# A change to a kernel

A Trainium2 kernel in Tile. Each change is traced through the code before it is run; then its result is given, and at the end why.

## The inputs

From the reference program:

~~~python
D_MODEL = 1024
BATCH = 1
SEQ = 256
DEPTH = 2
CTX_LEN = 256
GRID_W = 64
N_MOD = 9
D_FF = 2816
NORM_EPS = 1e-6
RWKV_HEAD = 64
D_RWKV = 3 * D_MODEL // 4
RWKV_HEADS = D_RWKV // RWKV_HEAD
DECAY_RANK = 64
ICLR_RANK = 64
GATE_RANK = 128
DECAY_SCALE = 0.606531
GN_EPS = 64e-5
D_FOURIER = D_MODEL // 4
FOURIER_GROUPS = 4
FOURIER_GROUP = D_FOURIER // FOURIER_GROUPS
D_A_IN = 3 * D_RWKV + DECAY_RANK + ICLR_RANK + GATE_RANK
D_EVEN_IN = D_A_IN + D_FOURIER
D_MIX_EVEN = D_RWKV + D_FOURIER
D_CONV = 3 * D_MODEL // 4
CONV_WIDTH = 31
POOL_WIDTHS = (2, 4, 8, 16)
D_POOL = D_MODEL // 4
POOL_GROUP = D_POOL // len(POOL_WIDTHS)
D_ODD_IN = 2 * D_CONV + D_POOL
D_MIX_ODD = D_CONV + D_POOL
kernel_name = 'hybrid_rwkv7_fnet_conformer_pool_dit'
_drawn_inputs = setup_inputs
def setup_inputs(seed: int = 0) -> dict:
    key = jax.random.key(seed)
    ks = iter(jax.random.split(key, 40))
    nrm = lambda shape, scale: scale * jax.random.normal(next(ks), shape, jnp.float32)
    ne, no = (DEPTH + 1) // 2, DEPTH // 2
    D = D_MODEL
    return {
        'x': nrm((BATCH, SEQ, D), 1.0),
        'c': nrm((BATCH, D), 1.0),
        'ctx': nrm((BATCH, CTX_LEN, D), 1.0),
        'c_ctx': nrm((D,), 1.0),
        'ada_w': nrm((DEPTH, D, N_MOD * D), 0.5 * D ** -0.5),
        'ada_b': nrm((DEPTH, N_MOD * D), 0.02),
        'norm_g': 1.0 + nrm((DEPTH, 3, D), 0.05),
        'ffn1_w_gu': nrm((DEPTH, D, 2 * D_FF), D ** -0.5),
        'ffn1_w_down': nrm((DEPTH, D_FF, D), D_FF ** -0.5),
        'ffn2_w_gu': nrm((DEPTH, D, 2 * D_FF), D ** -0.5),
        'ffn2_w_down': nrm((DEPTH, D_FF, D), D_FF ** -0.5),
        'e_w_in': nrm((ne, D, D_EVEN_IN), D ** -0.5),
        'e_mu': jax.random.uniform(next(ks), (ne, D_A_IN), jnp.float32),
        'e_w0': -1.0 + nrm((ne, 2, D_RWKV), 0.5),
        'e_w_up': nrm((ne, 2, DECAY_RANK, D_RWKV), DECAY_RANK ** -0.5),
        'e_a0': nrm((ne, 2, D_RWKV), 0.5),
        'e_a_up': nrm((ne, 2, ICLR_RANK, D_RWKV), ICLR_RANK ** -0.5),
        'e_g_up': nrm((ne, GATE_RANK, D_RWKV), GATE_RANK ** -0.5),
        'e_k_k': 1.0 + nrm((ne, D_RWKV), 0.1),
        'e_k_a': 1.0 + nrm((ne, D_RWKV), 0.1),
        'e_r_k': nrm((ne, D_RWKV), 0.1),
        'e_gn_w': 1.0 + nrm((ne, D_RWKV), 0.05),
        'e_gn_b': nrm((ne, D_RWKV), 0.02),
        'e_w_out': nrm((ne, D_MIX_EVEN, D), D_MIX_EVEN ** -0.5),
        'o_w_in': nrm((no, D, D_ODD_IN), D ** -0.5),
        'o_conv_w': nrm((no, CONV_WIDTH, D_CONV), CONV_WIDTH ** -0.5),
        'o_conv_b': nrm((no, D_CONV), 0.02),
        'o_cnorm_g': 1.0 + nrm((no, D_CONV), 0.05),
        'o_pool_w': nrm((no, len(POOL_WIDTHS), POOL_GROUP, POOL_GROUP), POOL_GROUP ** -0.5),
        'o_pool_scale': 1.0 + nrm((no, D_POOL), 0.1),
        'o_w_out': nrm((no, D_MIX_ODD, D), D_MIX_ODD ** -0.5),
        'final_g': 1.0 + nrm((D,), 0.05),
    }
def setup_inputs(seed=0):
    import zlib
    import numpy as np
    out = dict(_drawn_inputs(seed))
    spreads = {}
    factors = {'ctx': 4.215,
     'c_ctx': 6.139,
     'e_k_k': 7.934,
     'e_k_a': 2.699,
     'e_gn_w': 8.0,
     'e_gn_b': 31.376,
     'o_conv_b': 8.0,
     'o_cnorm_g': 6.484,
     'o_pool_scale': 4.614}
    for name, (base, spread) in spreads.items():
        noise = np.random.default_rng([zlib.crc32(name.encode()), seed]).standard_normal(out[name].shape)
        drawn = base * np.exp(spread * noise) if base else spread * noise
        out[name] = __import__('jax').numpy.asarray(drawn.astype(out[name].dtype))
    for name, factor in factors.items():
        out[name] = (out[name] * factor).astype(out[name].dtype)
    return out
~~~

## The kernel

This version passes the check below. Parts that the changes do not touch are left out, as marked.

~~~python
from contextlib import ExitStack
import numpy as np
import concourse.bass as bass
from concourse import mybir
F32 = mybir.dt.float32
F32R = mybir.dt.float32r
AF = mybir.ActivationFunctionType
ALU = mybir.AluOpType
AX = mybir.AxisListType
P = 128
D = 1024
KT = D // P
T = 256
DFF = 2816
FT = DFF // P
HF = FT // 2
NORM_EPS = 1e-6
CW = 64
NCH = T // CW
DR = 768
NP = DR // P
DECAY = 0.606531
GN_EPS = 64e-5
CONV = 31
C_IDENT, C_ONES, C_BD, C_HSEL, C_MASK, C_COEF, C_END = 0, 128, 256, 384, 416, 544, 544 + 8 * 65
def constants():
    c = np.zeros((P, C_END), np.float32)
    c[:, C_IDENT:C_IDENT + P] = np.eye(P, dtype=np.float32)
    c[:, C_ONES:C_ONES + P] = 1.0
    half = np.arange(P) // CW
    c[:, C_BD:C_BD + P] = half[:, None] == half[None, :]
    c[:, C_HSEL:C_HSEL + 2] = half[:, None] == np.arange(2)[None, :]
    s, t = np.arange(P) % CW, np.arange(CW)
    c[:, C_MASK:C_MASK + CW] = s[:, None] < t[None, :]
    c[:, C_MASK + CW:C_MASK + 2 * CW] = s[:, None] <= t[None, :]
    c[:, C_COEF:] = np.arange(8 * (CW + 1)) % (CW + 1) > 0
    return c
def dft():
    a = 2.0 * np.pi * np.outer(np.arange(CW), np.arange(CW)) / CW
    b = 2.0 * np.pi * np.outer(np.arange(T), np.arange(T)) / T
    z = np.zeros((P, 256 + 4 * T))
    for g in range(2):
        r = slice(g * CW, g * CW + CW)
        z[r, g * CW:g * CW + CW] = np.cos(a) / P
        z[r, P + g * CW:P + g * CW + CW] = np.sin(a) / P
    for i in range(2):
        z[:, 256 + i * T:256 + i * T + T] = np.cos(b[i * P:i * P + P])
        z[:, 256 + (2 + i) * T:256 + (2 + i) * T + T] = -np.sin(b[i * P:i * P + P])
    return z.astype(np.float32)
def pool_counts():
    t = np.arange(T)
    z = np.zeros((P, 2, T), np.float32)
    for g, w in enumerate((2, 4, 8, 16)):
        n = np.minimum(t + w - 1 - w // 2, T - 1) - np.maximum(t - w // 2, 0) + 1
        z[g % 2 * CW:g % 2 * CW + CW, g // 2, :] = 1.0 / n
    return z
def win_order():
    o = [18]
    for j in range(NP):
        o += [NP + j, 2 * NP + j, j]
    return o + [19, 20, 21]
def lay_out(a):
    def cols(v):
        return v.reshape(-1, P).T
    def tile_in(w):
        k, n = w.shape
        return w.reshape(k // P, P, n // P, P).transpose(2, 1, 0, 3)
    def tile_gu(w):
        return w.reshape(KT, P, 2, FT, P).transpose(3, 2, 1, 0, 4)
    def tile_down(w):
        return w.reshape(FT, P, KT, P).transpose(2, 1, 0, 3)
    d = {}
    d["tok"] = np.concatenate([a["x"][0], a["ctx"][0]], 0).T.reshape(KT, P, 2 * T).transpose(1, 0, 2)
# ... lines 74 to 89 left out
    up = np.concatenate([a["e_w_up"][0], a["e_a_up"][0]], 1)
    d["up"] = up.reshape(2, P, NP, P).transpose(2, 1, 0, 3)
    d["gup"] = a["e_g_up"][0].reshape(P, NP, P).transpose(1, 0, 2)
    es = [a["e_mu"][0], a["e_w0"][0].reshape(-1), a["e_a0"][0].reshape(-1)]
    es += [a["e_" + n][0] for n in ("k_k", "k_a", "r_k", "gn_w", "gn_b")]
    oo = [q for j in range(NP) for q in (j, NP + j)] + [12, 13]
    d["owin"] = tile_in(a["o_w_in"][0])[oo]
    d["owout"] = tile_in(a["o_w_out"][0])
    d["convw"] = a["o_conv_w"][0].T.reshape(NP, P, CONV).transpose(1, 0, 2)
    d["osmall"] = np.concatenate([cols(a["o_" + n][0]) for n in ("conv_b", "cnorm_g", "pool_scale")], 1)
    bw = np.zeros((2, P, P), np.float32)
# ... lines 101 to 105 left out
    d["esmall"] = np.concatenate([cols(v) for v in es], 1)
    return {k: np.ascontiguousarray(v) for k, v in d.items()}
class Net:
    def __init__(self, ctx, tc, ins, out):
        self.tc, self.nc, self.ins, self.out, self.ctx = tc, tc.nc, ins, out, ctx
        nc = self.nc
        pool = lambda name, bufs, **k: ctx.enter_context(tc.tile_pool(name=name, bufs=bufs, **k))
        self.keep = pool("keep", 1)
        self.wp = pool("wp", 2)
        self.ps = pool("ps", 2, space=bass.MemoryType.PSUM)
        self.n = 0
        self.cst = self.keep.tile([P, C_END], F32, name="cst")
# ... lines 118 to 120 left out
        self.small = self.keep.tile([P, ins["small"].shape[1]], F32, name="smallc")
        nc.gpsimd.dma_start(self.small, ins["small"])
        self.mhalf = self.keep.tile([P, 8], F32, name="mhalf")
        nc.vector.memset(self.mhalf, -0.5)
        self.jobs = []
    def nm(self, s):
        self.n += 1
        return f"{s}_{self.n}"
    def tmp(self, shape, tag, bufs=2):
        return self.keep.tile(shape, F32, tag=tag, name=self.nm(tag), bufs=bufs)
    def bank(self, tag, bufs=None):
        return self.ps.tile([P, 512], F32, tag=tag, name=self.nm(tag), **({"bufs": bufs} if bufs else {}))
    def weight(self, src):
        nc = self.nc
        k = src.shape[1]
        raw = self.wp.tile([P, KT, P], F32, tag="wraw", name=self.nm("wraw"), bufs=4)
        hi = self.hp.tile([P, KT, P], F32R, tag="whi", name=self.nm("whi"), bufs=2)
        lo = self.hp.tile([P, KT, P], F32R, tag="wlo", name=self.nm("wlo"), bufs=2)
        nc.sync.dma_start(raw[:, :k, :], src)
        with self.tc.high_priority():
            nc.scalar.copy(hi[:, :k, :], raw[:, :k, :])
            nc.vector.tensor_tensor(out=lo[:, :k, :], in0=raw[:, :k, :], in1=hi[:, :k, :].bitcast(F32), op=ALU.subtract)
        return hi, lo
    def mm3(self, ps, wh, wl, xh, xl, start, stop):
        mm = self.nc.tensor.matmul
        mm(ps, lhsT=wh, rhs=xh, start=start, stop=False)
        mm(ps, lhsT=wh, rhs=xl, start=False, stop=False)
        mm(ps, lhsT=wl, rhs=xh, start=False, stop=stop)
    def ada_setup(self):
        nc, ins = self.nc, self.ins
        cc = self.keep.tile([P, KT, 2], F32, name="ccol")
        nc.sync.dma_start(cc, ins["ccol"])
        self.cs = self.keep.tile([P, KT, 32], F32, name="ccs")
        nc.vector.memset(self.cs, 0.0)
        nc.scalar.activation(self.cs[:, :, 0:2], cc, AF.Silu)
        self.mod = {}
        for l, v in ((0, 0), (0, 1), (1, 0)):
            self.mod[l, v] = self.keep.tile([P, 72], F32, name=f"mod{l}{v}")
    def ada_first(self, b):
        nc = self.nc
        r = self.ap.tile([P, KT, 256], F32, tag="ada0", name=self.nm("ada0"), bufs=3)
        nc.sync.dma_start(r, self.ins["ada0"][b])
        ps = self.bank("misc")
# ... lines 164 to 167 left out
        sb = self.ap.tile([P, 256], F32, tag="ada1", name=self.nm("ada1"), bufs=2)
# ... lines 169 to 175 left out
    def ada_rows(self, pool, vecs):
        nc = self.nc
        self.ap = pool
        self.cb = {}
        for v in vecs:
            b = pool.tile([P, D], F32, name=self.nm("cb"))
            nc.gpsimd.dma_start(b, self.ins["crow"][v:v + 1, :].to_broadcast((P, D)))
            nc.scalar.activation(b, b, AF.Silu)
            self.cb[v] = b
    def ada_job(self, l, blk, vecs):
        nc = self.nc
        w = self.ap.tile([P, D], F32, tag="adaw", name=self.nm("adaw"), bufs=3)
        nc.gpsimd.dma_start(w, self.ins["adat"][l, blk])
        for v in vecs:
            junk = self.ap.tile([P, D], F32, tag="adaj", name=self.nm("adaj"), bufs=1)
            nc.vector.scalar_tensor_tensor(out=junk, in0=w, scalar=1.0, in1=self.cb[v], op0=ALU.mult,
                                           op1=ALU.mult, accum_out=self.mod[l, v][:, blk:blk + 1])
    def run_jobs(self, n):
        for _ in range(n):
            if self.jobs:
                self.jobs.pop(0)()
    def modcol(self, l, v, m, scale=None, g=None):
        nc = self.nc
        c = self.keep.tile([P, KT], F32, name=self.nm(f"mc{l}{v}{m}"))
        nc.vector.tensor_tensor(out=c, in0=self.mod[l, v][:, m * KT:(m + 1) * KT],
                                in1=self.small[:, (l * 9 + m) * KT:(l * 9 + m + 1) * KT], op=ALU.add)
        if scale is not None:
            nc.vector.tensor_scalar_mul(c, c, scale)
        if g is not None:
            nc.vector.scalar_tensor_tensor(out=c, in0=c, scalar=1.0, in1=g, op0=ALU.add, op1=ALU.mult)
        return c
    def normg(self, l, i):
        o = 144 + (l * 3 + i) * KT
        return self.small[:, o:o + KT]
    def stat(self, acc, hk, v, first):
        nc = self.nc
        s = acc[:, v * T:v * T + T]
        if first:
            nc.scalar.activation(s, hk, AF.Square)
            return
        sq = self.tmp([P, T], "sq")
        nc.scalar.activation(sq, hk, AF.Square)
        nc.vector.tensor_tensor(out=s, in0=s, in1=sq, op=ALU.add)
    def rstd(self, acc, n, dim, eps):
# ... lines 220 to 231 left out
        for i in range(m):
            nc.tensor.matmul(r[:, i * P:(i + 1) * P], lhsT=rs[:, i:i + 1].to_broadcast([P, P]),
                             rhs=self.ident, start=True, stop=True)
        return r
    def split(self, x, hi, lo):
        self.nc.scalar.copy(hi, x)
        self.nc.vector.tensor_tensor(out=lo, in0=x, in1=hi.bitcast(F32), op=ALU.subtract)
    def modulate(self, h, acc, ab, yh, yl, hp):
        nc = self.nc
        n = len(h) * T
        r = self.rstd(acc, n, D, NORM_EPS)
        for k in range(KT):
            t = hp.tile([P, n], F32, tag="hn", name=self.nm("hn"), bufs=2)
            for v in range(len(h)):
                s = slice(v * T, v * T + T)
                nc.vector.tensor_tensor(out=t[:, s], in0=h[v][:, k, :], in1=r[:, s], op=ALU.mult)
                nc.scalar.activation(t[:, s], t[:, s], AF.Identity, scale=ab[v][0][:, k:k + 1],
                                     bias=ab[v][1][:, k:k + 1])
            self.split(t[:, :n], yh[:, k, :n], yl[:, k, :n])
    def update(self, h, k, ps, gate, acc, last=True):
        nc = self.nc
        for v in range(len(h)):
            nc.vector.scalar_tensor_tensor(out=h[v][:, k, :], in0=ps[:, v * T:v * T + T],
                                           scalar=gate[v][:, k:k + 1], in1=h[v][:, k, :],
                                           op0=ALU.mult, op1=ALU.add)
            if last:
                self.stat(acc, h[v][:, k, :], v, k == 0)
    def ffn(self, w, h, yh, yl, gate, acc, hp, jobs):
# ... lines 260 to 262 left out
        for q, (f0, f1) in enumerate(parts):
            hh = hp.tile([P, KT, n], F32R, tag="hh", name=self.nm("hh"), bufs=1 if n > T else 3)
            hl = hp.tile([P, KT, n], F32R, tag="hl", name=self.nm("hl"), bufs=1 if n > T else 3)
            for f in range(f0, f1):
                self.run_jobs(jobs)
                pp = []
                for j in range(2):
                    wh, wl = self.weight(self.ins["gu"][w, f, j])
                    ps = self.bank("gu", 4)
                    for k in range(KT):
                        self.mm3(ps[:, :n], wh[:, k, :], wl[:, k, :], yh[:, k, :n], yl[:, k, :n],
                                 k == 0, k == KT - 1)
                    pp.append(ps)
                sg = hp.tile([P, n], F32, tag="sg", name=self.nm("sg"), bufs=2)
                nc.scalar.activation(sg, pp[0][:, :n], AF.Silu)
                hd = hp.tile([P, n], F32, tag="hd", name=self.nm("hd"), bufs=2)
                nc.vector.tensor_tensor(out=hd, in0=sg, in1=pp[1][:, :n], op=ALU.mult)
                self.split(hd, hh[:, f - f0, :], hl[:, f - f0, :])
            if n > T:
                self.down(w, h, gate, acc, [(f0, f1, hh, hl)], q == len(parts) - 1, jobs)
            else:
                parts_done = (parts_done if q else []) + [(f0, f1, hh, hl)]
        if n == T:
            self.down(w, h, gate, acc, parts_done, True, jobs)
    def down(self, w, h, gate, acc, parts, last, jobs):
        n = len(h) * T
        for k in range(KT):
            self.run_jobs(jobs)
            ps = self.bank("down", 2)
            for f0, f1, hh, hl in parts:
                wh, wl = self.weight(self.ins["down"][w, k][:, f0:f1, :])
                for f in range(f1 - f0):
                    self.mm3(ps[:, :n], wh[:, f, :], wl[:, f, :], hh[:, f, :], hl[:, f, :],
                             f0 + f == parts[0][0], f0 + f == parts[-1][1] - 1)
            self.update(h, k, ps, gate, acc, last)
    def even_params(self, mp):
        nc, ins = self.nc, self.ins
        self.mp = mp
        one = lambda shape, name: mp.tile(shape, F32, name=name)
        es = one([P, 74], "es")
        nc.sync.dma_start(es, ins["esmall"])
        self.mu_om, self.mu_hm = one([P, 20], "mu_om"), one([P, 20], "mu_hm")
        nc.vector.tensor_scalar(out=self.mu_om, in0=es[:, 0:20], scalar1=-1.0, scalar2=1.0, op0=ALU.mult, op1=ALU.add)
        nc.vector.tensor_scalar_mul(self.mu_hm, es[:, 0:20], 0.5)
        wa0 = one([P, 24], "wa0")
        nc.vector.tensor_scalar_mul(wa0, es[:, 20:44], 0.5)
        self.w0h, self.a0h = wa0[:, 0:12], wa0[:, 12:24]
        self.kk_c, ka_c, self.rk_c, self.gw_c, self.gb_c = (es[:, 44 + 6 * i:50 + 6 * i] for i in range(5))
        self.ka2, self.kab = one([P, NP], "ka2"), one([P, NP], "kab")
        nc.vector.tensor_scalar_mul(self.ka2, ka_c, 0.5)
        nc.vector.tensor_scalar(out=self.kab, in0=ka_c, scalar1=-0.5, scalar2=1.0, op0=ALU.mult, op1=ALU.add)
        self.hsel = self.cst[:, C_HSEL:C_HSEL + 32]
        self.bd = self.cst[:, C_BD:C_BD + P]
    def even_in(self, i, n, yh, yl):
        wh, wl = self.weight(self.ins["win"][i])
        ps = self.bank("down", 2)
        for k in range(KT):
            self.mm3(ps[:, :n], wh[:, k, :], wl[:, k, :], yh[:, k, :n], yl[:, k, :n], k == 0, k == KT - 1)
        return ps
    def shift(self, m, ps, z):
        nc, mp = self.nc, self.mp
        ns = z.shape[1]
        zp = mp.tile([P, 2, T + 2], F32, tag="zp", name=self.nm("zp"), bufs=1)
        nc.gpsimd.memset(zp[:, :ns, 0:T + 2:T + 1], 0.0)
        p3 = ps.rearrange("p (s t) -> p s t", s=2)[:, :ns, :]
        nc.scalar.copy(zp[:, :ns, 1:T + 1], p3)
        nc.scalar.activation(z, p3, AF.Copy, scale=self.mu_om[:, m:m + 1])
        s = self.f512()[:, :ns * T].rearrange("p (s t) -> p s t", s=ns)
        nc.vector.tensor_tensor(out=s, in0=zp[:, :ns, 0:T], in1=zp[:, :ns, 2:T + 2], op=ALU.add)
        nc.vector.scalar_tensor_tensor(out=z, in0=s, scalar=self.mu_hm[:, m:m + 1], in1=z, op0=ALU.mult, op1=ALU.add)
        return z
    def f512(self):
        return self.mp.tile([P, 512], F32, tag="f512", name=self.nm("f512"), bufs=4)
    def group(self, g, pool):
        t = lambda shape, tag, n=4: [pool.tile(shape, F32, tag=tag, name=self.nm(tag), bufs=n) for _ in range(n)]
        return {"g": g, "bk": t([P, 8, P], "bk"), "ar": t([P, NCH, 2, CW], "ar"), "ac": t([P, NCH, CW], "ac"),
                "A": t([P, 32, CW], "A", 1)[0], "v": [None] * 4, "bonus": [],
                "pc": self.mp.tile([P, 4, 8], F32, tag="pc", name=self.nm("pc"), bufs=2)}
    def project(self, w, h, o, gate, acc, hp):
        oh = hp.tile([P, KT, T], F32R, name=self.nm("oh"))
        ol = hp.tile([P, KT, T], F32R, name=self.nm("ol"))
        for k in range(KT):
            self.split(o[:, k, :], oh[:, k, :], ol[:, k, :])
        for k in range(KT):
            wh, wl = self.weight(self.ins[w][k])
            ps = self.bank("down", 2)
            for q in range(KT):
                self.mm3(ps[:, :T], wh[:, q, :], wl[:, q, :], oh[:, q, :], ol[:, q, :], q == 0, q == KT - 1)
            self.update(h, k, ps, gate, acc)
    def features(self, G, j, wa, kz, vz, rz):
        nc, mp, ins = self.nc, self.mp, self.ins
        c = lambda t: t[:, j:j + 1]
        up = mp.tile([P, 2, P], F32, tag="up", name=self.nm("up"), bufs=2)
# ... lines 356 to 358 left out
        ps = self.bank("misc")
# ... lines 360 to 363 left out
        for i in range(4):
            nc.tensor.transpose(pt[:, 32 * i:32 * i + 32], sb[0:32, P * i:P * i + P], self.ident[0:32, 0:32])
        mx = mp.tile([P, 4, 2], F32, tag="mx", name=self.nm("mx"), bufs=2)
        nc.vector.tensor_scalar_max(mx, pt[:, 0:128].rearrange("p (i q) -> p i q", i=4)[:, :, 0:2], 1e-24)
        inv = mp.tile([P, 4, 2], F32, tag="inv", name=self.nm("inv"), bufs=2)
        nc.gpsimd.tensor_tensor(out=inv, in0=mx, in1=self.mhalf.rearrange("p (i q) -> p i q", i=4), op=ALU.pow)
        pb = self.bank("misc")
        self.spread(pb, inv, 4)
        kk = mp.tile([P, 2, T], F32, tag="kk", name=self.nm("kk"), bufs=1)
        nc.vector.scalar_tensor_tensor(out=kk, in0=kz, scalar=c(self.kk_c),
                                       in1=pb.rearrange("p (s t) -> p s t", s=2), op0=ALU.mult, op1=ALU.mult)
        ms = []
        for d in range(2):
            x = (j % 2) * 2 + d
            rev = (lambda t: t[..., ::-1]) if d else (lambda t: t)
            ch = lambda t: t.rearrange("p s (c t) -> p s c t", c=NCH)
            pw, pa = self.bank("misc"), self.bank("misc")
            nc.tensor.matmul(pw, lhsT=up[0:64, d, :], rhs=wa[0:64].rearrange("p s t -> p (s t)"), start=True, stop=True)
            nc.tensor.matmul(pa, lhsT=up[64:128, d, :], rhs=wa[64:128].rearrange("p s t -> p (s t)"), start=True, stop=True)
            th, ath = self.f512(), self.f512()
            r3 = lambda t: t.rearrange("p (s t) -> p s t", s=2)
            q = d * NP + j
            nc.scalar.activation(rev(r3(th)), r3(pw), AF.Tanh, scale=0.5, bias=self.w0h[:, q:q + 1])
            nc.scalar.activation(rev(r3(ath)), r3(pa), AF.Tanh, scale=0.5, bias=self.a0h[:, q:q + 1])
            f = mp.tile([P, 8, CW + 1], F32, tag="ff", name=self.nm("ff"), bufs=1)
# ... lines 389 to 394 left out
            em = mp.tile([P, 8, CW + 1], F32, tag="em", name=self.nm("em"), bufs=1)
            ep = mp.tile([P, 8, CW + 1], F32, tag="ep", name=self.nm("ep"), bufs=1)
# ... lines 397 to 405 left out
            m1 = mp.tile([P, 2, T], F32, tag="m1", name=self.nm("m1"), bufs=2)
            nc.gpsimd.tensor_scalar(out=m1, in0=r3(ath), scalar1=c(self.ka2), scalar2=c(self.kab), op0=ALU.mult, op1=ALU.add)
            ms.append(m1)
            kd = self.f512()
            nc.gpsimd.tensor_tensor(out=r3(kd), in0=m1, in1=rev(kz), op=ALU.mult)
            nc.vector.tensor_tensor(out=bk[:, :, CW:], in0=c8(kd), in1=ep[:, :, 1:], op=ALU.mult)
            kr = ch(rev(kk))
            nc.gpsimd.tensor_tensor(out=G["ar"][x][:, :, 0, :], in0=kr[:, 0], in1=em[:, 0:NCH, 0:CW], op=ALU.mult)
            nc.gpsimd.tensor_tensor(out=G["ac"][x], in0=kr[:, 1], in1=em[:, NCH:, 0:CW], op=ALU.mult)
            nc.vector.tensor_tensor(out=G["ar"][x][:, :, 1, :], in0=ch(rev(rz))[:, 0], in1=em[:, 0:NCH, 1:], op=ALU.mult)
            G["v"][x] = vz
        t1, t2 = self.f512()[:, :T], self.f512()[:, :T]
        nc.gpsimd.tensor_tensor(out=t1, in0=ms[0][:, 0, :], in1=ms[1][:, 0, ::-1], op=ALU.add)
        nc.vector.scalar_tensor_tensor(out=t2, in0=rz[:, 0, :], scalar=c(self.rk_c), in1=kz[:, 0, :], op0=ALU.mult, op1=ALU.mult)
        nc.gpsimd.tensor_tensor(out=t1, in0=t1, in1=t2, op=ALU.mult)
        pc = self.bank("misc")
        nc.tensor.matmul(pc[:, :T], lhsT=self.bd, rhs=t1, start=True, stop=True)
        bonus = mp.tile([P, T], F32, tag="bonus", name=self.nm("bonus"), bufs=2)
        nc.vector.tensor_tensor(out=bonus, in0=pc[:, :T], in1=vz[:, 0, :], op=ALU.mult)
        G["bonus"].append(bonus)
    def spread(self, pb, v, n):
        for i in range(n):
            for q in range(2):
                self.nc.tensor.matmul(pb[64 * q:64 * q + 64, P * i:P * i + P], lhsT=v[:, i, q:q + 1].to_broadcast([P, CW]),
                                      rhs=self.ident, start=True, stop=True, tile_position=(0, 64 * q))
    def inverse(self, G):
        nc, mp = self.nc, self.mp
        mm = nc.tensor.matmul
        A = G["A"]
        for x in range(4):
            ps = self.bank("gu", 4)
            p3 = ps.rearrange("p (u t) -> p u t", u=8)
            for c in range(8):
                for hd in range(2):
                    r = slice(64 * hd, 64 * hd + 64)
                    an = G["ar"][x][r, c, 0, :] if c < NCH else G["ac"][x][r, c - NCH, :]
                    an = an.rearrange("p (b t) -> p b t", b=2)
                    for b in range(2):
                        o = 64 * hd + 32 * b
                        mm(p3[o:o + 32, c, :], lhsT=G["bk"][x][r, c, 32 * b:32 * b + 32],
                           rhs=an if b == 0 else an[:, ::-1, :], start=True, stop=True, tile_position=(64 * hd, o))
            nc.scalar.copy(A[:, 8 * x:8 * x + 8, :], p3)
        Y = mp.tile([P, 32, 32], F32, tag="Y", name=self.nm("Y"), bufs=1)
        Z = mp.tile([P, 32, 32], F32, tag="Z", name=self.nm("Z"), bufs=1)
        flat = lambda t: t.rearrange("p a b -> p (a b)")
        nc.vector.transpose(flat(Y), A[:, :, 0:32].rearrange("p u t -> p t u"))
        nc.scalar.activation(flat(Z), flat(Y), AF.Copy, scale=-1.0)
        nc.gpsimd.affine_select(out=flat(Z), in_=flat(Z), compare_op=ALU.is_gt, fill=0.0, base=0,
                                pattern=[[1, 32], [-1, 32]], channel_multiplier=0)
        nc.gpsimd.memset(flat(Z)[:, 0:1024:33], 1.0)
        for s in range(1, 31):
            n = 31 - s
            t = mp.tile([P, 256], F32, tag="sub", name=self.nm("sub"), bufs=1)
            t3 = t[:, :n * s].rearrange("p (a b) -> p a b", a=n)
            nc.vector.tensor_tensor(out=t3, in0=Y[:, s + 1:, s:s + 1].to_broadcast([P, n, s]),
                                    in1=Z[:, s:s + 1, 0:s].to_broadcast([P, n, s]), op=ALU.mult)
            nc.vector.tensor_tensor(out=Z[:, s + 1:, 0:s], in0=Z[:, s + 1:, 0:s], in1=t3, op=ALU.subtract)
        F = A
        Dt = mp.tile([P, 32, 32], F32, tag="Y", name=self.nm("Dt"), bufs=1)
        nc.vector.transpose(F[:, :, 0:32].rearrange("p u t -> p t u"), flat(Z))
        for hd in range(2):
            o = 64 * hd + 32
            nc.scalar.copy(F[o:o + 32, :, 32:], F[o:o + 32, :, 0:32])
            nc.gpsimd.memset(F[o:o + 32, :, 0:32], 0.0)
        nc.vector.transpose(Dt.rearrange("p u t -> p t u"), Z.rearrange("p t j -> p j t"))
        R1 = mp.tile([P, 32, 32], F32, tag="Z", name=self.nm("R1"), bufs=1)
        for i in range(2):
            ps = self.bank("gu", 4)
            p3 = ps.rearrange("p (u t) -> p u t", u=16)
            for u in range(16):
                for hd in range(2):
                    o = 64 * hd
                    mm(p3[o + 32:o + 64, u, :], lhsT=A[o:o + 32, 16 * i + u, 32:64], rhs=Dt[o:o + 32, 16 * i + u, :],
                       start=True, stop=True, tile_position=(o, o + 32))
            for hd in range(2):
                o = 64 * hd + 32
                nc.scalar.copy(R1[o:o + 32, 16 * i:16 * i + 16, :], p3[o:o + 32])
        for i in range(2):
            ps = self.bank("gu", 4)
            p3 = ps.rearrange("p (u t) -> p u t", u=16)
            for u in range(16):
                for hd in range(2):
                    o = 64 * hd
                    mm(p3[o:o + 32, u, :], lhsT=R1[o + 32:o + 64, 16 * i + u, :], rhs=F[o + 32:o + 64, 16 * i + u, 32:64],
                       start=True, stop=True, tile_position=(o + 32, o))
            for hd in range(2):
                o = 64 * hd
                nc.scalar.activation(F[o:o + 32, 16 * i:16 * i + 16, 32:64], p3[o:o + 32], AF.Copy, scale=-1.0)
        G["F"] = F
    def chain(self, G, mp):
        nc = self.nc
        mm = nc.tensor.matmul
        mask = self.cst[:, C_MASK:C_MASK + P]
        Ys = mp.tile([P, 4, NCH, CW], F32, tag="ys", name=self.nm("ys"), bufs=1)
        X = None
        F = G["F"].rearrange("p (x c) t -> p x c t", x=4)
        for step in range(8):
            s, c = (1, step) if step < 4 else (0, step - 4)
            ch = s * 4 + c
            UV = mp.tile([P, 4, 2, CW], F32, tag="UV", name=self.nm("UV"), bufs=2)
            ps = self.bank("gu", 4)
            p4 = ps.rearrange("p (x h i) -> p x h i", x=4, h=2)
            for x in range(4):
                v = G["v"][x][:, s, :]
                if x % 2:
                    vr = mp.tile([P, CW], F32, tag="vr", name=self.nm("vr"), bufs=2)
                    nc.gpsimd.tensor_copy(vr, v[:, ::-1][:, c * CW:c * CW + CW])
                else:
                    vr = v[:, c * CW:c * CW + CW]
                mm(ps[64:128, x * P:x * P + P], lhsT=vr, rhs=self.ident, start=True, stop=True, tile_position=(0, 64))
            nc.scalar.copy(UV[64:128], p4[64:128])
            BK = mp.tile([P, 4, P], F32, tag="BK", name=self.nm("BK"), bufs=2)
# ... lines 518 to 522 left out
            RG = mp.tile([P, 2, 4, P], F32, tag="RG", name=self.nm("RG"), bufs=2)
            for hd in range(2):
                r = slice(64 * hd, 64 * hd + 64)
                ps = self.bank("gu", 4)
                if s:
# ... lines 528 to 531 left out
                    nc.vector.tensor_tensor(out=RG[64:128, hd, :, 0:CW], in0=p3,
                                            in1=mask[64:128, 0:CW].unsqueeze(1).to_broadcast([64, 4, CW]), op=ALU.mult)
                else:
                    p3 = ps.rearrange("p (x t) -> p x t", x=4)
                    for x in range(4):
# ... lines 537 to 546 left out
            RH = mp.tile([P, 4, CW], F32, tag="RH", name=self.nm("RH"), bufs=2)
            nc.scalar.copy(RH, p3)
            if X is not None:
                ps = self.bank("down", 2)
                p3 = ps[:, :T].rearrange("p (x i) -> p x i", x=4)
                for x in range(4):
                    for hd in range(2):
                        o = 64 * hd
                        a = G["ac"][x][o:o + 64, c, :] if s else G["ar"][x][o:o + 64, c, 0, :]
                        mm(p3[o:o + 64, x, :], lhsT=a, rhs=X[o:o + 64, x, :], start=True, stop=True, tile_position=(o, o))
                nc.vector.tensor_tensor(out=RH, in0=p3, in1=RH, op=ALU.add)
# ... lines 558 to 566 left out
            if s == 0:
                ps = self.bank("gu", 4)
                p3 = ps[:, :T].rearrange("p (x i) -> p x i", x=4)
                for x in range(4):
                    rv = (lambda t: t[:, ::-1]) if x % 2 else (lambda t: t)
                    for hd in range(2):
                        o = 64 * hd
# ... lines 574 to 579 left out
            if step < 7:
# ... lines 581 to 585 left out
                        mm(p3[o:o + 64, x, :], lhsT=BK[:, x, o:o + 64], rhs=UV[:, x, hd, :], start=True, stop=True,
                           tile_position=(0, o))
                Xn = mp.tile([P, 4, CW], F32, tag="X", name=self.nm("X"), bufs=2)
                pcb = G["pc"][:, :, ch:ch + 1].to_broadcast([P, 4, CW])
                if X is None:
                    nc.vector.tensor_tensor(out=Xn, in0=p3, in1=pcb, op=ALU.mult)
                else:
                    xs = mp.tile([P, 4, CW], F32, tag="xs", name=self.nm("xs"), bufs=1)
                    nc.vector.tensor_tensor(out=xs, in0=p3, in1=X, op=ALU.add)
                    nc.vector.tensor_tensor(out=Xn, in0=xs, in1=pcb, op=ALU.mult)
                X = Xn
        done = []
        for q in range(2):
            y = mp.tile([P, T], F32, tag="yy", name=self.nm("yy"), bufs=2)
            nc.gpsimd.tensor_tensor(out=y.rearrange("p (c t) -> p c t", c=NCH), in0=Ys[:, 2 * q], in1=Ys[:, 2 * q + 1], op=ALU.add)
            done.append((2 * G["g"] + q, y, G["bonus"][q]))
        return done
    def rwkv_out(self, j, y, bonus, gs):
        nc, mp = self.nc, self.mp
        gup = mp.tile([P, P], F32, tag="gup", name=self.nm("gup"), bufs=2)
        nc.sync.dma_start(gup, self.ins["gup"][j])
        pm = self.bank("misc")
        nc.tensor.matmul(pm[:, :T], lhsT=self.bd, rhs=y, start=True, stop=True)
        yc = self.f512()[:, :T]
        nc.vector.scalar_tensor_tensor(out=yc, in0=pm[:, :T], scalar=-1.0 / CW, in1=y, op0=ALU.mult, op1=ALU.add)
        sq = self.f512()
        nc.scalar.activation(sq[:, :T], yc, AF.Square)
        ps = self.bank("misc")
        nc.tensor.matmul(ps[0:32, :T], lhsT=self.hsel, rhs=sq[:, :T], start=True, stop=True)
        sb = self.f512()
        nc.scalar.copy(sb[0:32, :T], ps[0:32, :T])
        pt = self.bank("misc")
        for i in range(2):
            nc.tensor.transpose(pt[:, 32 * i:32 * i + 32], sb[0:32, P * i:P * i + P], self.ident[0:32, 0:32])
        mx = mp.tile([P, 4, 2], F32, tag="mx", name=self.nm("mx"), bufs=2)
        nc.vector.tensor_scalar(out=mx[:, 0:2, :], in0=pt[:, 0:64].rearrange("p (i q) -> p i q", i=2)[:, :, 0:2],
                                scalar1=1.0 / CW, scalar2=GN_EPS, op0=ALU.mult, op1=ALU.add)
        inv = mp.tile([P, 4, 2], F32, tag="inv", name=self.nm("inv"), bufs=2)
        nc.gpsimd.tensor_tensor(out=inv[:, 0:2, :], in0=mx[:, 0:2, :],
                                in1=self.mhalf[:, 0:4].rearrange("p (i q) -> p i q", i=2), op=ALU.pow)
        pb = self.bank("misc")
        self.spread(pb, inv, 2)
        nc.vector.tensor_tensor(out=yc, in0=yc, in1=pb[:, :T], op=ALU.mult)
        nc.scalar.activation(yc, yc, AF.Identity, scale=self.gw_c[:, j:j + 1], bias=self.gb_c[:, j:j + 1])
        nc.gpsimd.tensor_tensor(out=yc, in0=yc, in1=bonus, op=ALU.add)
        pg = self.bank("misc")
        nc.tensor.matmul(pg[:, :T], lhsT=gup, rhs=gs, start=True, stop=True)
        nc.vector.tensor_tensor(out=self.o[:, j, :], in0=yc, in1=pg[:, :T], op=ALU.mult)
    def fourier(self, i, u, ft):
        nc, mp = self.nc, self.mp
# ... lines 636 to 642 left out
        for n in range(2):
            for m in range(2):
                nc.tensor.matmul(po[:, :T], lhsT=cs[:, n * T + m * P:n * T + m * P + P],
                                 rhs=ft[:, 256 + (2 * m + n) * T:256 + (2 * m + n) * T + T], start=q == 0, stop=q == 3)
                q += 1
        nc.vector.tensor_copy(self.o[:, NP + i, :], po[:, :T])
    def odd(self, yh, yl, o, mp):
        nc, ins = self.nc, self.ins
        os_ = mp.tile([P, 14], F32, name="osmall")
        nc.sync.dma_start(os_, ins["osmall"])
        cw = mp.tile([P, NP, CONV], F32, name="convw")
        nc.sync.dma_start(cw, ins["convw"])
        nc.vector.tensor_scalar_mul(cw, cw, 0.5)
        pw = mp.tile([P, 2, P], F32, name="poolw")
        nc.sync.dma_start(pw, ins["poolw"])
        pcnt = mp.tile([P, 2, T], F32, name="poolc")
        nc.sync.dma_start(pcnt, ins["poolc"])
        acc = mp.tile([P, T], F32, name="oacc")
        def win(i):
            wh, wl = self.weight(ins["owin"][i])
            ps = self.bank("down", 2)
            for k in range(KT):
                self.mm3(ps[:, :T], wh[:, k, :], wl[:, k, :], yh[:, k, :], yl[:, k, :], k == 0, k == KT - 1)
            return ps
        half = CONV // 2
        for j in range(NP):
            pa, pb = win(2 * j), win(2 * j + 1)
            th = mp.tile([P, T], F32, tag="oth", name=self.nm("oth"), bufs=2)
            nc.scalar.activation(th, pb[:, :T], AF.Tanh, scale=0.5)
            u = mp.tile([P, T + 2 * half], F32, tag="ou", name=self.nm("ou"), bufs=2)
# ... lines 673 to 683 left out
        for i in range(2):
            ps = win(2 * NP + i)
            pad = 16
            q = mp.tile([P, T + 2 * pad], F32, tag="oq", name=self.nm("oq"), bufs=1)
            nc.gpsimd.memset(q, 0.0)
            nc.scalar.copy(q[:, pad:pad + T], ps[:, :T])
            sm = mp.tile([P, T], F32, tag="osum", name=self.nm("osum"), bufs=1)
            cur, lo, n = q, 0, T + 2 * pad
            for lev in range(2 * i + 2):
                sh = 1 if lev == 0 else 1 << (lev - 1)
                back, fwd = (1, 0) if lev == 0 else (sh, sh)
                nxt = mp.tile([P, T + 2 * pad], F32, tag=f"os{lev}", name=self.nm("os"), bufs=1)
                a, b = lo + back, n - fwd
                nc.vector.tensor_tensor(out=nxt[:, a:b], in0=cur[:, a - back:b - back], in1=cur[:, a + fwd:b + fwd], op=ALU.add)
                cur, lo, n = nxt, a, b
                if lev >= 2 * i:
                    r = slice(64 * (lev - 2 * i), 64 * (lev - 2 * i) + 64)
                    nc.vector.tensor_tensor(out=sm[r], in0=nxt[r, pad:pad + T], in1=pcnt[r, i, :], op=ALU.mult)
            nc.vector.tensor_tensor(out=sm, in0=sm, in1=q[:, pad:pad + T], op=ALU.subtract)
            pp = self.bank("misc")
            nc.tensor.matmul(pp[:, :T], lhsT=pw[:, i, :], rhs=sm, start=True, stop=True)
            nc.scalar.activation(o[:, NP + i, :], pp[:, :T], AF.Copy, scale=os_[:, 12 + i:13 + i])
        r = self.rstd(acc, T, DR, NORM_EPS)
        for j in range(NP):
            nc.vector.tensor_tensor(out=o[:, j, :], in0=o[:, j, :], in1=r[:, :T], op=ALU.mult)
            nc.scalar.activation(o[:, j, :], o[:, j, :], AF.Silu, scale=os_[:, 6 + j:7 + j])
def body(tc, ins, out, upto=None):
    with ExitStack() as ctx:
        nc = tc.nc
        net = Net(ctx, tc, ins, out)
        net.ada_setup()
        spill = tc.dram_tile([P, KT, T], F32, name="spill")
        acc = net.keep.tile([P, 2 * T], F32, name="acc")
        with ExitStack() as yp:
            with tc.tile_pool(name="hc", bufs=1, side="right") as hcp:
                hc = hcp.tile([P, KT, T], F32, name="hctx")
                hl = hcp.tile([P, KT, T], F32, name="hlat")
                nc.gpsimd.dma_start(hl, ins["tok"][:, :, :T])
# ... lines 722 to 726 left out
                with tc.tile_pool(name="f1", bufs=1) as fp:
                    net.hp = fp
                    net.ada_rows(fp, (0, 1))
                    for b in range(KT):
                        net.ada_first(b)
                    ab = [(net.modcol(0, v, 1, g=net.normg(0, 0)), net.modcol(0, v, 0)) for v in range(2)]
                    net.jobs = [lambda m=m, k=k: net.ada_job(0, m * KT + k, (0, 1) if m < 5 else (0,))
                                for m in range(2, 9) for k in range(KT)]
                    yh = fp.tile([P, KT, 2 * T], F32R, name="yh")
                    yl = fp.tile([P, KT, 2 * T], F32R, name="yl")
# ... lines 737 to 741 left out
                if upto == "f1":
                    nc.sync.dma_start(out[:, :, :T], hl)
                    nc.sync.dma_start(out[:, :, T:], hc)
                    return
                ab = [(net.modcol(0, v, 4, g=net.normg(0, 1)), net.modcol(0, v, 3)) for v in range(2)]
                ypool = yp.enter_context(tc.tile_pool(name="ey", bufs=1))
                yh = ypool.tile([P, KT, 2 * T], F32R, name="eyh")
                yl = ypool.tile([P, KT, 2 * T], F32R, name="eyl")
                nc.gpsimd.dma_start(spill, hl)
                net.modulate(h, acc, ab, yh, yl, hcp)
            op = ctx.enter_context(ExitStack())
            ob = op.enter_context(tc.tile_pool(name="ob", bufs=1, side="right")).tile([P, KT, T], F32, name="ob")
            net.o = ob
            mx = op.enter_context(ExitStack())
            zp = mx.enter_context(tc.tile_pool(name="zz", bufs=1, side="right"))
            mp = mx.enter_context(tc.tile_pool(name="mix", bufs=1, side="right"))
            net.even_params(mp)
            net.hp = ypool
            order = win_order()
            z, G = {}, {}
            for i, m in enumerate(order):
                n = 1 if m < NP or m > 18 else 2
                ps = net.even_in(i, n * T, yh, yl)
                z[m] = zp.tile([P, n, T], F32, name=f"z{m}")
                if m < 20:
                    net.shift(m, ps, z[m])
                else:
                    nc.scalar.copy(z[m][:, 0, :], ps[:, :T])
                if m == 18:
                    nc.scalar.activation(z[m][0:64], z[m][0:64], AF.Tanh)
                if m == 19:
                    gs = z[m][:, 0, :]
                    nc.scalar.activation(gs, gs, AF.Tanh, scale=0.5)
                    nc.vector.tensor_scalar(out=gs, in0=gs, scalar1=0.5, scalar2=0.5, op0=ALU.mult, op1=ALU.add)
                if m in (0, 1):
                    if m == 0:
                        G[0] = net.group(0, mp)
                    net.features(G[0], m, z[18], z[NP + m], z[2 * NP + m], z[m])
                    if m == 1:
                        net.inverse(G[0])
        with tc.tile_pool(name="late", bufs=1) as lp:
            for g in range(3):
                if g:
                    for j in (2 * g, 2 * g + 1):
                        net.features(G[g], j, z[18], z[NP + j], z[2 * NP + j], z[j])
                    net.inverse(G[g])
                if g + 1 < 3:
                    G[g + 1] = net.group(g + 1, lp if g == 0 else mp)
                for j, y, bonus in net.chain(G[g], lp):
                    net.rwkv_out(j, y, bonus, gs)
            ft = lp.tile([P, 32 * CW], F32, tag="A", name="dftc", bufs=1)[:, :256 + 4 * T]
            nc.sync.dma_start(ft, ins["dft"])
            for i in range(2):
                net.fourier(i, z[20 + i][:, 0, :], ft)
        mx.close()
        hl = ctx.enter_context(tc.tile_pool(name="hl2", bufs=1)).tile([P, KT, T], F32, name="hlat2")
        nc.sync.dma_start(hl, spill)
        h = [hl]
        with tc.tile_pool(name="wo", bufs=1) as wo:
            net.hp = wo
            net.project("wout", h, ob, [net.modcol(0, 0, 5)], acc, wo)
        op.close()
        if upto == "h0_mix":
            nc.sync.dma_start(out, hl)
            return
        def half_ffn(l, i, w, jobs):
            o = 3 * (i // 2) * 2
            with tc.tile_pool(name=f"f{l}{i}", bufs=1) as fp:
                net.hp = fp
                net.ada_rows(fp, (0,))
                ab = [(net.modcol(l, 0, o + 1, g=net.normg(l, i)), net.modcol(l, 0, o))]
                yh = fp.tile([P, KT, T], F32R, name=f"yh{l}{i}")
                yl = fp.tile([P, KT, T], F32R, name=f"yl{l}{i}")
                net.modulate(h, acc, ab, yh, yl, fp)
                net.run_jobs(8)
                gate = [net.modcol(l, 0, o + 2, scale=0.5)]
                net.ffn(w, h, yh, yl, gate, acc, fp, jobs)
        net.jobs = [lambda m=m, k=k: net.ada_job(1, m * KT + k, (0,)) for m in range(9) for k in range(KT)]
        half_ffn(0, 2, 1, 1)
        if upto == "h0_f2":
            nc.sync.dma_start(out, hl)
            return
        half_ffn(1, 0, 2, 2)
        if upto == "h1_f1":
            nc.sync.dma_start(out, hl)
            return
        with tc.tile_pool(name="odd", bufs=1) as mp:
            net.hp = mp
            ab = [(net.modcol(1, 0, 4, g=net.normg(1, 1)), net.modcol(1, 0, 3))]
            yh, yl = mp.tile([P, KT, T], F32R, name="yho"), mp.tile([P, KT, T], F32R, name="ylo")
            net.modulate(h, acc, ab, yh, yl, mp)
            ob = mp.tile([P, KT, T], F32, name="oo")
            net.odd(yh, yl, ob, mp)
            net.project("owout", h, ob, [net.modcol(1, 0, 5)], acc, mp)
        if upto == "h1_mix":
            nc.sync.dma_start(out, hl)
            return
        half_ffn(1, 2, 3, 1)
        if upto == "h1_f2":
            nc.sync.dma_start(out, hl)
            return
        with tc.tile_pool(name="fin", bufs=1) as fp:
            r = net.rstd(acc, T, D, NORM_EPS)
            fg = net.small[:, 192:192 + KT]
            ot = fp.tile([P, KT, T], F32, name="ot")
# ... lines 847 to 851 left out
def kernel(**inputs):
# ... lines 853 to 857 left out
    ins = {k: nc.dram_tensor(f"in_{k}_dram", v.shape, mybir.dt.from_np(v.dtype), kind="ExternalInput").ap()
           for k, v in laid.items()}
    out = nc.dram_tensor("out_0_dram", (P, KT, T), F32, kind="ExternalOutput").ap()
# ... lines 861 to 863 left out
    o = r.results[0]["out_0_dram"]
    return np.ascontiguousarray(o.transpose(2, 1, 0).reshape(1, T, D))
~~~

## The check

Each version is built for the chip and then run in the instruction-level simulator with its race detector on. The run must end, and the outputs must be finite and agree with the reference within bounds. A version can fail by a data race, a semaphore race, a deadlock, NaN or inf, wrong values, a read of memory that it has not written, or a refusal by the build. The simulator fills memory that was never written with NaN and refuses most reads of bytes that still belong to an earlier tile. Tile gives a tile its slot at its first write; tiles of one tag take their slots in the order in which the code first writes them, while other ready work may be reordered; a deadlock over slots is found when the kernel is built.

## Change 1, to the kernel above

~~~diff
--- before.py
+++ after.py
@@ -336,7 +336,7 @@
     def group(self, g, pool):
         t = lambda shape, tag, n=4: [pool.tile(shape, F32, tag=tag, name=self.nm(tag), bufs=n) for _ in range(n)]
         return {"g": g, "bk": t([P, 8, P], "bk"), "ar": t([P, NCH, 2, CW], "ar"), "ac": t([P, NCH, CW], "ac"),
-                "A": t([P, 32, CW], "A", 1)[0], "v": [None] * 4, "bonus": [],
+                "A": t([P, 32, CW], "A", 1)[0], "v": [None] * 4, "bonus": [], "y": [],
                 "pc": self.mp.tile([P, 4, 8], F32, tag="pc", name=self.nm("pc"), bufs=2)}
     def project(self, w, h, o, gate, acc, hp):
         oh = hp.tile([P, KT, T], F32R, name=self.nm("oh"))
@@ -372,6 +372,7 @@
         kk = mp.tile([P, 2, T], F32, tag="kk", name=self.nm("kk"), bufs=1)
         nc.vector.scalar_tensor_tensor(out=kk, in0=kz, scalar=c(self.kk_c),
                                        in1=pb.rearrange("p (s t) -> p s t", s=2), op0=ALU.mult, op1=ALU.mult)
+        yield
         ms = []
         for d in range(2):
             x = (j % 2) * 2 + d
@@ -414,6 +415,7 @@
             nc.gpsimd.tensor_tensor(out=G["ac"][x], in0=kr[:, 1], in1=em[:, NCH:, 0:CW], op=ALU.mult)
             nc.vector.tensor_tensor(out=G["ar"][x][:, :, 1, :], in0=ch(rev(rz))[:, 0], in1=em[:, 0:NCH, 1:], op=ALU.mult)
             G["v"][x] = vz
+            yield
         t1, t2 = self.f512()[:, :T], self.f512()[:, :T]
         nc.gpsimd.tensor_tensor(out=t1, in0=ms[0][:, 0, :], in1=ms[1][:, 0, ::-1], op=ALU.add)
         nc.vector.scalar_tensor_tensor(out=t2, in0=rz[:, 0, :], scalar=c(self.rk_c), in1=kz[:, 0, :], op0=ALU.mult, op1=ALU.mult)
@@ -423,6 +425,7 @@
         bonus = mp.tile([P, T], F32, tag="bonus", name=self.nm("bonus"), bufs=2)
         nc.vector.tensor_tensor(out=bonus, in0=pc[:, :T], in1=vz[:, 0, :], op=ALU.mult)
         G["bonus"].append(bonus)
+        yield
     def spread(self, pb, v, n):
         for i in range(n):
             for q in range(2):
@@ -445,6 +448,7 @@
                         mm(p3[o:o + 32, c, :], lhsT=G["bk"][x][r, c, 32 * b:32 * b + 32],
                            rhs=an if b == 0 else an[:, ::-1, :], start=True, stop=True, tile_position=(64 * hd, o))
             nc.scalar.copy(A[:, 8 * x:8 * x + 8, :], p3)
+            yield
         Y = mp.tile([P, 32, 32], F32, tag="Y", name=self.nm("Y"), bufs=1)
         Z = mp.tile([P, 32, 32], F32, tag="Z", name=self.nm("Z"), bufs=1)
         flat = lambda t: t.rearrange("p a b -> p (a b)")
@@ -460,6 +464,8 @@
             nc.vector.tensor_tensor(out=t3, in0=Y[:, s + 1:, s:s + 1].to_broadcast([P, n, s]),
                                     in1=Z[:, s:s + 1, 0:s].to_broadcast([P, n, s]), op=ALU.mult)
             nc.vector.tensor_tensor(out=Z[:, s + 1:, 0:s], in0=Z[:, s + 1:, 0:s], in1=t3, op=ALU.subtract)
+            if s % 6 == 0:
+                yield
         F = A
         Dt = mp.tile([P, 32, 32], F32, tag="Y", name=self.nm("Dt"), bufs=1)
         nc.vector.transpose(F[:, :, 0:32].rearrange("p u t -> p t u"), flat(Z))
@@ -468,6 +474,7 @@
             nc.scalar.copy(F[o:o + 32, :, 32:], F[o:o + 32, :, 0:32])
             nc.gpsimd.memset(F[o:o + 32, :, 0:32], 0.0)
         nc.vector.transpose(Dt.rearrange("p u t -> p t u"), Z.rearrange("p t j -> p j t"))
+        yield
         R1 = mp.tile([P, 32, 32], F32, tag="Z", name=self.nm("R1"), bufs=1)
         for i in range(2):
             ps = self.bank("gu", 4)
@@ -492,6 +499,7 @@
                 o = 64 * hd
                 nc.scalar.activation(F[o:o + 32, 16 * i:16 * i + 16, 32:64], p3[o:o + 32], AF.Copy, scale=-1.0)
         G["F"] = F
+        yield
     def chain(self, G, mp):
         nc = self.nc
         mm = nc.tensor.matmul
@@ -594,12 +602,11 @@
                     nc.vector.tensor_tensor(out=xs, in0=p3, in1=X, op=ALU.add)
                     nc.vector.tensor_tensor(out=Xn, in0=xs, in1=pcb, op=ALU.mult)
                 X = Xn
-        done = []
+            yield
         for q in range(2):
             y = mp.tile([P, T], F32, tag="yy", name=self.nm("yy"), bufs=2)
             nc.gpsimd.tensor_tensor(out=y.rearrange("p (c t) -> p c t", c=NCH), in0=Ys[:, 2 * q], in1=Ys[:, 2 * q + 1], op=ALU.add)
-            done.append((2 * G["g"] + q, y, G["bonus"][q]))
-        return done
+            G["y"].append((2 * G["g"] + q, y, G["bonus"][q]))
     def rwkv_out(self, j, y, bonus, gs):
         nc, mp = self.nc, self.mp
         gup = mp.tile([P, P], F32, tag="gup", name=self.nm("gup"), bufs=2)
@@ -707,6 +714,12 @@
         for j in range(NP):
             nc.vector.tensor_tensor(out=o[:, j, :], in0=o[:, j, :], in1=r[:, :T], op=ALU.mult)
             nc.scalar.activation(o[:, j, :], o[:, j, :], AF.Silu, scale=os_[:, 6 + j:7 + j])
+def drive(gens, n):
+    while gens and n:
+        if next(gens[0], gens) is gens:
+            gens.pop(0)
+        else:
+            n -= 1
 def body(tc, ins, out, upto=None):
     with ExitStack() as ctx:
         nc = tc.nc
@@ -758,7 +771,7 @@
             net.even_params(mp)
             net.hp = ypool
             order = win_order()
-            z, G = {}, {}
+            z, G, first = {}, {}, []
             for i, m in enumerate(order):
                 n = 1 if m < NP or m > 18 else 2
                 ps = net.even_in(i, n * T, yh, yl)
@@ -776,18 +789,23 @@
                 if m in (0, 1):
                     if m == 0:
                         G[0] = net.group(0, mp)
-                    net.features(G[0], m, z[18], z[NP + m], z[2 * NP + m], z[m])
+                    first += [net.features(G[0], m, z[18], z[NP + m], z[2 * NP + m], z[m])]
                     if m == 1:
-                        net.inverse(G[0])
+                        first += [net.inverse(G[0])]
+                drive(first, 2)
+            drive(first, 1000)
         with tc.tile_pool(name="late", bufs=1) as lp:
             for g in range(3):
-                if g:
-                    for j in (2 * g, 2 * g + 1):
-                        net.features(G[g], j, z[18], z[NP + j], z[2 * NP + j], z[j])
-                    net.inverse(G[g])
-                if g + 1 < 3:
+                side = []
+                if g < 2:
                     G[g + 1] = net.group(g + 1, lp if g == 0 else mp)
-                for j, y, bonus in net.chain(G[g], lp):
+                    for j in (2 * g + 2, 2 * g + 3):
+                        side.append(net.features(G[g + 1], j, z[18], z[NP + j], z[2 * NP + j], z[j]))
+                    side.append(net.inverse(G[g + 1]))
+                for _ in net.chain(G[g], lp):
+                    drive(side, 3)
+                drive(side, 1000)
+                for j, y, bonus in G[g]["y"]:
                     net.rwkv_out(j, y, bonus, gs)
             ft = lp.tile([P, 32 * CW], F32, tag="A", name="dftc", bufs=1)[:, :256 + 4 * T]
             nc.sync.dma_start(ft, ins["dft"])
~~~

### Trace

1. Hunks in order.
 - group: the dict gains `"y": []`; the tags bk, ar, ac, A, pc are unchanged.
 - features: it becomes a generator that yields after `kk`, after each `d`, and after `G["bonus"].append(bonus)`. It touches tags up, kk, m1, bonus, f512, mx, inv and PSUM tag misc.
 - inverse: it becomes a generator that yields after each of four x, at each s divisible by 6, after `Dt`, and at the end. It touches Y, Z, sub, A and PSUM tag gu.
 - chain: it yields after each step, and results go to `G["y"]`. It touches ys, UV, BK, RG, RH, X, yy and PSUM tags gu and down.
 - drive: a new helper that pulls n yields from a list of generators.
 - body, first loop: the features and inverse of group 0 are queued in `first`, with `drive(first, 2)` per order entry and a final flush.
 - body, late loop: features and inverse of group g+1 are driven three yields per chain step of group g. They are flushed before `rwkv_out` of group g.

2. Does `drive` end correctly? `next(gens[0], gens)` returns the list itself as the default only when the generator is exhausted, and a bare `yield` gives None. An exhausted generator is popped without charging n, so no work is lost. `drive(first, 1000)` and `drive(side, 1000)` flush the rest: one features has 1+2+1 = 4 yields, and inverse has 4+5+1+1 = 11 (s = 6, 12, 18, 24, 30). Two features and one inverse give 19, below 1000. Closed.

3. Are names bound before use in the first loop? `win_order()` gives 18, 6, 12, 0, 7, 13, 1, and so on. At m = 0, z[18], z[6], z[12] and z[0] exist; at m = 1, z[7], z[13] and z[1] exist. The arguments are evaluated when the generator object is made, so later changes of `m` do not alter them. inverse is queued after both features and reads `G["bk"]`, `G["ar"]` and `G["ac"]`, which are filled by then. The flush runs before the late pool opens, so `G["F"]` is set before `chain(G[0])`. Closed.

4. Does any f512 tile stay live across a yield where `shift` or another generator takes f512 in between? `th`, `ath` and `kd` are made and consumed inside one `d`; `t1` and `t2` are made after the last `d` yield and consumed before the final yield. What crosses yields is kk, `ms`, up and the G tiles. kk has one slot, but only one features runs at a time because `drive` works on `gens[0]`. m1 has two slots and two tiles per features. Some features lines are left out, so tiles made only there are not judged. Nothing printed is in conflict.

5. Do group tiles collide? Group 0 lives in mp, group 1 in lp, group 2 in mp again. Group 2's features are emitted while `chain(G[1])` runs, after all of `chain(G[0])`. So the four slots of bk, ar and ac, and the one of A, have had their last group 0 readers emitted. pc has two slots for three groups, and group 0's last reader is `chain(G[0])`. Closed for these tags.

6. Does the PSUM sharing of chain and inverse hold? Tag gu has four banks, and each bank is filled and drained between yields in the printed lines; X lives in SBUF with two slots. Parts of chain are left out, so no more is claimed.

7. What about `bonus`? The unchanged line is `bonus = mp.tile([P, T], F32, tag="bonus", name=self.nm("bonus"), bufs=2)`. Its only printed later reader is `nc.gpsimd.tensor_tensor(out=yc, in0=yc, in1=bonus, op=ALU.add)` in `rwkv_out`. Counting from the start:
 - features j = 0 writes bonus into slot 0, features j = 1 into slot 1.
 - At g = 0, `side` now holds features j = 2 and j = 3, and these are driven inside the loop over `net.chain(G[0], lp)`.
 - `rwkv_out` for j = 0 and 1 comes only after `drive(side, 1000)`.
 After chain step 0 three yields of features 2 are emitted. After step 1 its fourth is taken, so the third bonus tile is written there, and features 3 gives its first two yields. After step 2 its last two follow, with the fourth bonus. Both slots still belong to tiles 0 and 1, whose reader has not been emitted. Before the change, `rwkv_out(0)` and `rwkv_out(1)` preceded features 2 in the code, which freed the slots.

8. Can the scheduler escape by moving `rwkv_out(0)` ahead of the third bonus write? Other ready work may be reordered, so the question is whether `rwkv_out(0)` can become ready while that write waits. It starts with `pm = self.bank("misc")`, and `bank` without a count uses the PSUM pool's default, `self.ps = pool("ps", 2, ...)`, so misc has two slots. In features, the bank before the bonus is `pc = self.bank("misc")`, filled by the `self.bd` matmul and read by the bonus multiply itself.
 - pc of j = 2 takes one misc slot; its reader is the third bonus write, which waits for a bonus slot. That bank is not released.
 - features 3 can still pass through the other misc slot one tile at a time in the printed pairs: `pw` is read by the `th` activation and then freed for `pa`. If some unprinted pair needs both slots at once, it stops here already.
 - pc of j = 3 takes the second misc slot; its reader is the fourth bonus write, which also waits, being behind the third in the tag.
 - `pm` of `rwkv_out(0)` is a later tile of tag misc. Tiles of one tag are first written in code order, so it cannot overtake pc of j = 2 or j = 3. No slot is free for it.

9. The cycle: bonus tile 2 needs bonus tile 0 or 1 released; those need the gpsimd adds of `rwkv_out(0)` or `rwkv_out(1)`; these depend through `yc` on `pm` in misc; `pm` needs pc of j = 2 or j = 3 released; those need bonus tiles 2 and 3 written. `rwkv_out(1)` uses misc after `rwkv_out(0)`, so freeing slot 1 first is no escape. No engine choice or priority breaks this, since each edge is a data dependency or a slot hold with fixed tag order. PSUM offers no spare bank either: misc 2, gu 4 and down 2 make the 8 banks that the Trainium skill's PSUM page gives per partition.

10. Remaining places. `yy` has two slots in lp and two tiles per group, read by `rwkv_out` before the next group's chain ends. `gs` is written at m = 19, before the late loop. mx and inv are used locally. No added operand meets a new engine or memory, and no pool gains a tag, so no space question arises.

11. Weighing: the first loop, `drive`, the group tiles and the yields hold on the printed lines. The bonus tag does not: four tiles are live across two slots, and the misc banks held by the waiting bonus writes shut out the only reader that would free a slot. This is met on every schedule, and a slot deadlock is found when the kernel is built. It is not overwritten data, because Tile waits for the slot rather than reusing it. The forecast is a deadlock at the build.

Verdict before the run: it deadlocks (chance of passing: 4 in 100).

### Result

The version deadlocked.

~~~text
DeadlockException: Deadlock detected!
Tile gup_1329_7015 (needed by I-7016, InstDMACopy from kernel.py::613) is waiting for a slot of tag 'gup' of pool 'mix' (bufs=2); all of that tag's slots are held by gup_1056_5717, gup_1067_5747.
Tile wraw_1530_7986 (needed by I-7989, InstDMACopy from kernel.py::139) is waiting for a slot of tag 'wraw' of pool 'wp' (bufs=4); all of that tag's slots are held by wraw_1511_7848, wraw_1515_7881, wraw_1520_7916, wraw_1525_7951.
Tile bonus_882_4725 (needed by I-4726, InstTensorTensor from kernel.py::426) is waiting for a slot of tag 'bonus' of pool 'mix' (bufs=2); all of that tag's slots are held by bonus_631_3347, bonus_682_3557.
Tile dftc_7793 (needed by I-7794, InstDMACopy from kernel.py::811) is waiting for a slot of tag 'A' of pool 'late' (bufs=1); all of that tag's slots are held by A_817_4491.
Tile ff_1130_5920 (needed by I-5921, InstMemset from kernel.py::390) is waiting for a slot of tag 'ff' of pool 'mix' (bufs=1); all of that tag's slots are held by ff_1120_5892.
Tile misc_1057_5719 (needed by I-5720, InstMatmult from kernel.py::615) is waiting for a slot of tag 'misc' of pool 'ps' (bufs=2); all of that tag's slots are held by misc_881_4723, misc_930_4892.
Tile vr_1227_6409 (needed by I-6410, InstTensorCopy from kernel.py::520) is waiting for a slot of tag 'vr' of pool 'late' (bufs=2); all of that tag's slots are held by vr_1208_6231, vr_1209_6235.
If the tiles on a line above must be live at the same time, raise bufs= for their tag or give some of them another tag.
  line 879, in kernel: with tile.TileContext(nc) as tc:
~~~

## Trying a fix

Steps 7 to 9 found this fault: bonus_882, the third bonus, waits at line 426 for bonus_631 or bonus_682, while misc_1057, `pm` of line 615, waits for misc_881 and misc_930. Four bonuses need homes; the rows `self.o[:, j, :]` are still unused and add no bytes.

~~~diff
--- before.py
+++ after.py
@@ -423,5 +423,5 @@
         pc = self.bank("misc")
         nc.tensor.matmul(pc[:, :T], lhsT=self.bd, rhs=t1, start=True, stop=True)
-        bonus = mp.tile([P, T], F32, tag="bonus", name=self.nm("bonus"), bufs=2)
+        bonus = self.o[:, j, :]
         nc.vector.tensor_tensor(out=bonus, in0=pc[:, :T], in1=vz[:, 0, :], op=ALU.mult)
         G["bonus"].append(bonus)
~~~

Each j has its own row of `ob`, so no bonus write waits for a slot, and both misc banks drain to `pm`. In `rwkv_out` the gpsimd add reads the row before the final multiply overwrites it, an order that Tile keeps. `net.o` is set before the first features, and `mix` shrinks by 2 KiB per partition. The remaining risk is a second slot conflict in a left-out line that the first one hid. Chance of passing: 88 in 100.

The patched version passed the check.

The run confirms that the deadlock is gone; no left-out line hid a second slot conflict for the check to find. It was a simulator run, not one on a chip. The patch cures the fault: every j has its own row. It adds no order that the data did not already force, since the last multiply of `rwkv_out` already follows the add through `yc`. The interleaving of change 1 stays whole, and the printed code shows no other place to mend.

## Why change 1 failed

The deciding rule comes from the message and the check's text: a tag's slots go to its tiles in code order of first write, and a held slot is not reused. Before change 1, `rwkv_out` of a group preceded the next group's `features`, so the readers could free both bonus slots without needing a bank held for a third bonus.

On a chip. The build stops while the instructions are being ordered, so no program exists and nothing reaches a chip.

The trace in hindsight. Step 7 decided it by counting four bonus tiles for two slots; steps 8 and 9 closed the cycle through misc.

One false detail: step 8 says of `rwkv_out` "It starts with `pm = self.bank("misc")`". The `gup` tile and its DMA come first, and the message shows two `gup` tiles holding both slots of that tag. The tag lists of step 1 are also incomplete: they omit the printed `ff`, `em` and `ep` of `features` and `vr` and `xs` of `chain`, though the verdict does not rest on them.

Recounted and right: 4 yields per `features`, 11 for `inverse`, 19 together, and the yield order over chain steps 0 to 2.

The message settles that both misc slots are held when `pm` asks. The second holder is `pc` of j = 3: `misc_1057` comes after it in the tag, so it had its slot already, and its reader, the fourth bonus write, waits behind `bonus_882`. The earlier stop at an unprinted pair that step 8 allowed for did not occur. Steps 4 and 6 also left room for lines that are not printed; the patched version passed with the same interleaving, so no deadlock or wrong value came from them in the check.

To carry over. When a change moves a producer of group g+1 ahead of the reader of group g, count the live tiles of each tag that crosses the two against its `bufs`. Then check whether the waiting writer holds a slot of another tag that the freeing reader needs.
